# A change to a kernel

A Trainium2 kernel in raw Bass for eight cores. Each change is traced through the code before it is run; then its result is given, and at the end why.

## The inputs

From the reference program:

~~~python
D_MODEL = 1024
BATCH = 8
SEQ = 4096
DEPTH = 1
CTX_LEN = 256
GRID_W = 64
EPS = 1e-6
CHUNK = 128
A_GROUPS = 8
A_WIDTH = 1024
A_GROUP_DIM = A_WIDTH // A_GROUPS
N_HEADS = 16
N_KV_HEADS = 4
HEAD_DIM = 64
B_WIDTH = N_HEADS * HEAD_DIM
KV_WIDTH = N_KV_HEADS * HEAD_DIM
WINDOW = 128
BLOCK = 128
ROPE_BASE = 10000.0
N_EXPERTS = 16
CAPACITY_FACTOR = 2
D_EXPERT = 2048
OFF_U = 0
OFF_VA = OFF_U + A_WIDTH
OFF_Q = OFF_VA + A_WIDTH
OFF_K = OFF_Q + B_WIDTH
OFF_VB = OFF_K + KV_WIDTH
OFF_GATE = OFF_VB + KV_WIDTH
IN_COLS = OFF_GATE + 2 * D_MODEL
def setup_inputs(seed: int = 0) -> dict:
    key = jax.random.key(seed)
    ks = jax.random.split(key, 24)
    f32 = jnp.float32
    D = D_MODEL
    def nrm(k, shape, s):
        return jax.random.normal(k, shape, f32) * s
    return {
        "x": nrm(ks[0], (BATCH, SEQ, D), 1.0),
        "c": nrm(ks[1], (BATCH, D), 1.0),
        "ctx": nrm(ks[2], (BATCH, CTX_LEN, D), 1.0),
        "c_ctx": nrm(ks[3], (D,), 1.0),
        "w_ada": nrm(ks[4], (DEPTH, D, 6 * D), 0.3 * D ** -0.5),
        "b_ada": nrm(ks[5], (DEPTH, 6 * D), 0.02),
        "norm1_g": 1.0 + nrm(ks[6], (DEPTH, D), 0.05),
        "w_in": nrm(ks[7], (DEPTH, D, IN_COLS), D ** -0.5),
        "b_merge_gate": nrm(ks[8], (DEPTH, 2 * D), 0.02),
        "gmlp_ln_g": 1.0 + nrm(ks[9], (DEPTH, A_WIDTH), 0.05),
        "gmlp_ln_b": nrm(ks[10], (DEPTH, A_WIDTH), 0.02),
        "w_spatial": nrm(ks[11], (DEPTH, A_GROUPS, CHUNK, CHUNK), CHUNK ** -0.5),
        "b_spatial": nrm(ks[12], (DEPTH, A_GROUPS, CHUNK), 0.02),
        "attn_sink": nrm(ks[13], (DEPTH, N_HEADS), 0.5),
        "w_proj_a": nrm(ks[14], (DEPTH, A_WIDTH, D), A_WIDTH ** -0.5),
        "w_proj_b": nrm(ks[15], (DEPTH, B_WIDTH, D), B_WIDTH ** -0.5),
        "w_out": nrm(ks[16], (DEPTH, D, D), D ** -0.5),
        "norm2_g": 1.0 + nrm(ks[17], (DEPTH, D), 0.05),
        "w_router": nrm(ks[18], (DEPTH, D, N_EXPERTS), D ** -0.5),
        "w_exp_gate": nrm(ks[19], (DEPTH, N_EXPERTS, D, D_EXPERT), D ** -0.5),
        "w_exp_up": nrm(ks[20], (DEPTH, N_EXPERTS, D, D_EXPERT), D ** -0.5),
        "w_exp_down": nrm(ks[21], (DEPTH, N_EXPERTS, D_EXPERT, D), D_EXPERT ** -0.5),
        "final_g": 1.0 + nrm(ks[22], (D,), 0.05),
    }
~~~

## The kernel

This version passes the check below. Parts that the changes do not touch are left out, as marked.

~~~python
import numpy as np
from contextlib import ExitStack
import concourse.bass as bass
import concourse.mybir as mybir
from concourse.bass_utils import run_bass_kernel_spmd
F32 = mybir.dt.float32
BF16 = mybir.dt.bfloat16
I32 = mybir.dt.int32
AF = mybir.ActivationFunctionType
ALU = mybir.AluOpType
AX = mybir.AxisListType
D = 1024
L = 4096
NT = 32
CTX = 256
NE = 16
CAP = 512
# ... lines 18 to 22 left out
        self.sem = sem
        self.n = 0
    def inc(self, inst):
        self.n += 1
        return inst.then_inc(self.sem, 1)
def _build():
    nc = bass.Bass("TRN2", target_bir_lowering=False)
    pe, act, dve, pool, sp = nc.tensor, nc.scalar, nc.vector, nc.gpsimd, nc.sync
    KIN = "ExternalInput"
    def din(name, shape, dt=F32):
        return nc.dram_tensor(name, list(shape), dt, kind=KIN).ap()
    x_d = din("x", [L, D])
    ctx_d = din("ctx", [CTX, D])
    cc_d = din("cc", [128, 8, 2])
    wada_d = din("w_ada", [D, 6 * D])
    badafp_d = din("bada_fp", [128, 16])
    badabc_d = din("bada_bc", [128, 4 * D])
    n1g_d = din("n1g_fp", [128, 8])
    n2g_d = din("n2g_bc", [128, D])
    fg_d = din("fg_bc", [128, D])
    lng_d = din("lng_bc", [128, D])
    lnb_d = din("lnb_bc", [128, D])
    bmg_d = din("bmg_bc", [128, 2 * D])
    wsT_d = din("wsT", [128, 8, 128])
    wsP_d = din("wsP", [128, 8, 128])
    bs_d = din("bs_pg", [128, 8])
    sink_d = din("sink_bc", [128, 16])
    wr_d = din("wr", [128, 8, NE])
    win_d = din("w_in", [D, 5632])
    wpa_d = din("w_proj_a", [D, D])
    wpb_d = din("w_proj_b", [D, D])
    wout_d = din("w_out", [D, D])
    weg_d = din("w_exp_gate", [NE, D, DE])
    weu_d = din("w_exp_up", [NE, D, DE])
    wed_d = din("w_exp_down", [NE, DE, D])
    cos_d = din("rope_cos", [128, NT, 2, 16])
    sin_d = din("rope_sin", [128, NT, 2, 16])
# ... lines 60 to 67 stand in the diff
    h2_d = nc.dram_tensor("h2_s", [L, D], BF16, kind="Internal").ap()
    aff_d = nc.dram_tensor("aff_s", [L, NE], F32, kind="Internal").ap()
    wg_s = nc.dram_tensor("wg_s", [NE, 4, 128, 8, 512], BF16, kind="Internal").ap()
    wu_s = nc.dram_tensor("wu_s", [NE, 4, 128, 8, 512], BF16, kind="Internal").ap()
    wd_s = nc.dram_tensor("wd_s", [NE, 128, 16, D], BF16, kind="Internal").ap()
    g1_s = nc.dram_tensor("g1_s", [128, D], F32, kind="Internal").ap()
    sem = nc.alloc_semaphore
    V = Own(sem("dve_own"))
    A = Own(sem("act_own"))
    def rows(t):
        return slice(t * 128, (t + 1) * 128)
    def half(h):
        return slice(h * 512, (h + 1) * 512)
    def join(engines, targets):
        for e in engines:
            for s, v in targets:
                e.wait_ge(s, v)
    def dve_rstd(st, ci, co, n=1, sc=8):
        v = st[:, sc:sc + n]
        ti = st[:, sc + n:sc + 2 * n].bitcast(I32)
        tt = st[:, sc + 2 * n:sc + 3 * n]
        y = st[:, co:co + n]
        V.inc(dve.tensor_scalar(out=v, in0=st[:, ci:ci + n], scalar1=1.0 / D, scalar2=EPS, op0=ALU.mult, op1=ALU.add))
        V.inc(dve.tensor_single_scalar(out=ti, in_=v.bitcast(I32), scalar=1, op=ALU.arith_shift_right)
              ._wait_ge(V.sem, V.n))
        V.inc(dve.tensor_scalar(out=y.bitcast(I32), in0=ti, scalar1=-1.0, scalar2=float(0x5f3759df), op0=ALU.mult,
                                op1=ALU.add)._wait_ge(V.sem, V.n))
        for _ in range(3):
            V.inc(dve.tensor_tensor(out=tt, in0=y, in1=y, op=ALU.mult)._wait_ge(V.sem, V.n))
            V.inc(dve.tensor_tensor(out=tt, in0=tt, in1=v, op=ALU.mult)._wait_ge(V.sem, V.n))
            V.inc(dve.tensor_scalar(out=tt, in0=tt, scalar1=-0.5, scalar2=1.5, op0=ALU.mult, op1=ALU.add)
                  ._wait_ge(V.sem, V.n))
            V.inc(dve.tensor_tensor(out=y, in0=y, in1=tt, op=ALU.mult)._wait_ge(V.sem, V.n))
# ... lines 101 to 112 left out
    def pool_cast_to(upto):
        while cast_n[0] < min(upto, 160):
            ex, j = divmod(cast_n[0], 10)
            if j < 8:
                u = j // 2
                src, dst = (wgv, wg_s) if j % 2 == 0 else (wuv, wu_s)
                i = pool.dma_start(out=dst[ex, u], in_=src[ex, :, :, u * 512:(u + 1) * 512])
            else:
                c = slice((j - 8) * 8, (j - 7) * 8)
# ... lines 122 to 124 left out
    with ExitStack() as top:
        uniq = [0]
        def sb(stack, name, shape, dt=F32):
            uniq[0] += 1
            return stack.enter_context(nc.sbuf_tensor("s%d_%s" % (uniq[0], name), list(shape), dt))
        ident_f = sb(top, "ident_f", [128, 128])
        ident_b = sb(top, "ident_b", [128, 128], BF16)
        A1 = sb(top, "A1", [128, 8, 2])
        B1 = sb(top, "B1", [128, 8, 2])
# ... lines 134 to 140 stand in the diff
        ps = [top.enter_context(nc.psum_tensor("ps%d" % i, [128, 512], F32)) for i in range(8)]
        def bank_b(i):
            return ps[i][:].bitcast(BF16)
        p1w = ExitStack()
        w1 = sb(p1w, "w1", [128, 8, 3072], BF16)
        wpa = sb(p1w, "wpa", [128, 8, D], BF16)
        wsT = sb(p1w, "wsT", [128, 8, 128], BF16)
        s_w1 = sem("w1_loaded")
        def pool_w1():
# ... lines 150 to 168 left out
        with ExitStack() as ph:
# ... lines 170 to 182 left out
            def stage0_sp():
                sp.dma_start(out=ident_f[:], in_=ident_d).then_inc(s_ident, 16)
                for dst, src in ((cc, cc_d), (bada_fp, badafp_d), (bada_bc, badabc_d), (n1g, n1g_d), (n2g, n2g_d)):
                    sp.dma_start(out=dst[:], in_=src).then_inc(s_c0, 16)
# ... lines 187 to 212 left out
            def stage0_dve():
# ... lines 214 to 218 left out
                for k in range(8):
                    dve.tensor_copy(out=sc_rep[:, k, :], in_=sc[:, k, 0:1].to_broadcast([128, 128])).then_inc(s_screp, 1)
# ... lines 221 to 232 left out
                V.inc(dve.tensor_tensor(out=A1[:], in0=A1[:], in1=n1g[:].unsqueeze(2).to_broadcast([128, 8, 2]),
                                        op=ALU.mult)._wait_ge(V.sem, V.n))
# ... lines 235 to 237 left out
                V.inc(dve.tensor_tensor(out=A2_bc[:], in0=A2_bc[:], in1=n2g[:], op=ALU.mult)._wait_ge(V.sem, V.n))
# ... lines 239 to 252 left out
        with ExitStack() as ph:
# ... lines 254 to 277 left out
            def stage1_sp():
                join([sp], end0)
                for dst, src in ((wsP, wsP_d), (bs, bs_d), (lng, lng_d), (lnb, lnb_d), (bga, bmg_d[:, 0:D])):
                    sp.dma_start(out=dst[:], in_=src).then_inc(s_c1, 16)
# ... lines 282 to 290 left out
            def act_square(t):
# ... lines 292 to 294 left out
                act.activation(out=xhats[t % 2][:], in_=xts[t % 3][:], func=AF.Square,
                               accum_out=sm[t % 3][:, 0:1]).then_inc(s_psq, 1)
            def act_T(t, g):
# ... lines 298 to 300 left out
                for j in range(4):
                    k = 4 * g + j
                    i = act.activation(out=hTs[t % 2][:, k, :], in_=ps[g][:, j * 128:(j + 1) * 128], func=AF.Identity,
                                       bias=B1[:, k, 0:1], scale=A1[:, k, 0:1])
                i.then_inc(s_aact, 1)
            def act_v(t, h):
# ... lines 307 to 309 left out
                act.activation(out=vs[:, half(h)], in_=ps[2 + h][:], func=AF.Gelu_apprx_tanh,
                               accum_out=sm[t % 3][:, 2 + h:3 + h]).then_inc(s_aact, 1)
            def act_vsq(t):
                act.wait_ge(s_adve, 3 * t + 1)
                act.wait_ge(s_aact, 9 * t + 4)
                act.activation(out=junk[:], in_=vs[:], func=AF.Square, bias=sm[t % 3][:, 4:5],
                               accum_out=sm[t % 3][:, 5:6]).then_inc(s_aact, 1)
# ... lines 317 to 321 left out
            def act_ga(t, h):
                act.wait_ge(s_adve, 3 * t + 2 + h)
                act.activation(out=gas[t % 3][:, half(h)], in_=gas[t % 3][:, half(h)], func=AF.Tanh,
                               scale=0.5).then_inc(s_aact, 1)
            def act_yaT(t, g):
# ... lines 327 to 329 left out
                act.activation(out=yaT[:, 4 * g:4 * g + 4, :].rearrange("p a b -> p (a b)"), in_=bank_b(6 + g)[:, 0:512],
                               func=AF.Copy).then_inc(s_cact, 1)
# ... lines 332 to 428 left out
            def dve_pro(t):
                st = sm[t % 3]
# ... lines 431 to 433 left out
                dve.tensor_scalar(out=xhats[t % 2][:], in0=xts[t % 3][:], scalar1=st[:, 1:2], scalar2=None,
                                  op0=ALU.mult).then_inc(s_px, 1)
            def dve_ln(t):
                st = sm[t % 3]
# ... lines 438 to 440 left out
                dve.tensor_scalar(out=st[:, 4:5], in0=st[:, 4:5], scalar1=-1.0 / D, scalar2=None,
                                  op0=ALU.mult).then_inc(s_adve, 1)
# ... lines 443 to 450 left out
            def dve_mix(t, h):
# ... lines 452 to 454 left out
                dve.tensor_tensor(out=t1[:, half(h)], in0=ps[4 + h][:], in1=lng[:, half(h)], op=ALU.mult).then_inc(s_bdve, 1)
# ... lines 456 to 459 left out
                dve.tensor_tensor(out=yas[t % 2][:, half(h)], in0=t1[:, half(h)], in1=us[t % 2][:, half(h)],
                                  op=ALU.mult).then_inc(s_bdve, 1)
            def dve_ma(t, h):
# ... lines 463 to 466 left out
                dve.scalar_tensor_tensor(out=mas[t % 2][:, half(h)], in0=gas[t % 3][:, half(h)], scalar=1.0,
                                         in1=ps[6 + h][:], op0=ALU.add, op1=ALU.mult).then_inc(s_cdve, 1)
            def dve_ga(t, h):
# ... lines 470 to 472 left out
                dve.tensor_tensor(out=gas[t % 3][:, half(h)], in0=ps[2 + h][:], in1=bga[:, half(h)],
                                  op=ALU.add).then_inc(s_adve, 1)
# ... lines 475 to 533 left out
        s_3pe, s_3act, s_3dve = sem("rt_pe"), sem("rt_act"), sem("rt_dve")
# ... lines 535 to 537 left out
        NC_ = 2
        with ExitStack() as ph:
# ... lines 540 to 573 left out
            lg = sb(ph, "lg", [128, NE])
            lg2 = sb(ph, "lg2", [128, NE])
# ... lines 576 to 596 left out
            def sp_x2(n):
# ... lines 598 to 602 left out
                src = ctx_d[rows(n), :] if n < NC_ else x_d[rows(n - NC_), :]
# ... lines 604 to 638 left out
            def take(which, banks, s, v):
# ... lines 640 to 814 left out
            def act_sq2(n):
# ... lines 816 to 818 left out
                act.activation(out=xhats[n % 2][:], in_=xts[n % 2][:], func=AF.Square,
                               accum_out=smA[n % 3][:, 0:1]).then_inc(s_2sq, 1)
            def act_T2(n, g):
# ... lines 822 to 831 left out
                for j in range(4):
                    k = 4 * g + j
                    i = act.activation(out=hT[:, k, :], in_=ps[qb(n, g)][:, j * 128:(j + 1) * 128], func=AF.Identity,
                                       bias=B1[:, k, col:col + 1], scale=A1[:, k, col:col + 1])
                i.then_inc(s_qact, 1)
            def act_q(t, h):
# ... lines 838 to 841 left out
                act.activation(out=qsb[:, half(h)], in_=ps[qb(n, 2 + h)][:], func=AF.Copy).then_inc(s_qact, 1)
            def act_kv(n):
# ... lines 844 to 857 left out
                act.activation(out=qsb[:, 1024:1280], in_=KV[:, 0:256], func=AF.Copy).then_inc(s_qact, 1)
                act.activation(out=Vd[:, :, 0:64], in_=KV[:, 256:512].rearrange("p (h d) -> p h d", h=4),
                               func=AF.Copy).then_inc(s_qact, 1)
            def act_KT(n):
# ... lines 862 to 866 left out
                act.activation(out=KT[:].rearrange("p a b -> p (a b)"), in_=bank_b(qb(n, 3 if ctx else 5))[0:64, 0:512],
                               func=AF.Copy).then_inc(s_qact, 1)
            def act_QT(t, h4):
# ... lines 870 to 873 left out
                act.activation(out=QTs[t % 3][:, h4 * 4:h4 * 4 + 4, :].rearrange("p a b -> p (a b)"),
                               in_=bank_b(qb(n, 6 + h4))[0:64, 0:512], func=AF.Copy).then_inc(s_qact, 1)
# ... lines 876 to 881 left out
            def act_exp(t, kvh, i):
# ... lines 883 to 885 left out
                act.activation(out=PTs[(kvh % 2) * 5 + i][:], in_=ps[s_bank(t, use_qk(t, kvh, i))][:], func=AF.Exp,
                               scale=0.125).then_inc(s_exp, 1)
            def act_ybT(t, g):
# ... lines 889 to 892 left out
                act.activation(out=ybTs[t % 2][:, 4 * g:4 * g + 4, :].rearrange("p a b -> p (a b)"),
                               in_=bank_b(s_bank(t, 4 * nk + 4 + g))[:, 0:512], func=AF.Copy).then_inc(s_tya, 1)
            def act_gb(t, h):
                act.wait_ge(s_2dve, 8 * t + 1 + h)
                act.activation(out=gb[:, half(h)], in_=gb[:, half(h)], func=AF.Tanh, scale=0.5).then_inc(s_2act, 1)
            def act_mgT(t, g):
# ... lines 899 to 901 left out
                act.activation(out=mgT[:, 4 * g:4 * g + 4, :].rearrange("p a b -> p (a b)"), in_=bank_b(6 + g)[:, 0:512],
                               func=AF.Copy).then_inc(s_2act, 1)
            def act_x1sq(t):
# ... lines 905 to 908 left out
                act.activation(out=h2fs[t % 2][:], in_=xres[:], func=AF.Square,
                               accum_out=smBs[t % 2][:, 2:3]).then_inc(s_2act, 1)
            def act_h2T(t, g):
# ... lines 912 to 914 left out
                act.activation(out=h2T[:, 4 * g:4 * g + 4, :].rearrange("p a b -> p (a b)"), in_=ps[7][:],
                               func=AF.Copy).then_inc(s_3act, 1)
            def act_rexp(t):
                act.wait_ge(s_3dve, 3 * t + 1)
                act.activation(out=lg[:], in_=ps[7][:, 0:NE], func=AF.Exp, bias=smBs[t % 2][:, 4:5],
                               accum_out=smBs[t % 2][:, 5:6]).then_inc(s_3act, 1)
# ... lines 921 to 972 left out
            def dve_pro2(n):
                st = smA[n % 3]
# ... lines 975 to 977 left out
                dve.tensor_scalar(out=xhats[n % 2][:], in0=xts[n % 2][:], scalar1=st[:, 1:2], scalar2=None,
                                  op0=ALU.mult).then_inc(s_2px, 1)
# ... lines 980 to 987 left out
            def dve_rope(t, j):
# ... lines 989 to 995 left out
                dve.tensor_tensor(out=tv[0], in0=x1, in1=cb, op=ALU.mult).then_inc(s_rdve, 1)
# ... lines 997 to 1000 left out
                dve.tensor_tensor(out=d1, in0=tv[0], in1=tv[1], op=ALU.subtract).then_inc(s_rdve, 1)
                dve.tensor_tensor(out=tv[3], in0=x2, in1=cb, op=ALU.mult).then_inc(s_rdve, 1)
                dve.wait_ge(s_rdve, base + 3)
                dve.wait_ge(s_rpool, pb + 2)
                dve.tensor_tensor(out=d2, in0=tv[2], in1=tv[3], op=ALU.add).then_inc(s_rdve, 1)
            def dve_QT(t, h4):
# ... lines 1007 to 1010 left out
                dve.tensor_copy(out=QTs[t % 3][:, h4 * 4:h4 * 4 + 4, :].rearrange("p a b -> p (a b)"),
                                in_=bank_b(qb(n, 6 + h4))[0:64, 0:512]).then_inc(s_qdve, 1)
            def dve_mask(t, kvh, i):
                mi = keys(t)[i][2]
                if mi is not None:
                    pt = PTs[(kvh % 2) * 5 + i]
                    dve.wait_ge(s_exp, sc_at(t, kvh, i))
                    dve.tensor_tensor(out=pt[:], in0=pt[:], in1=mask[:, mi, :], op=ALU.mult).then_inc(s_msk, 1)
            def dve_yb(t, kvh):
# ... lines 1020 to 1026 left out
                V.inc(dve.reciprocal(out=den[:, 4:8], in_=den[:, 0:4])._wait_ge(V.sem, V.n))
# ... lines 1028 to 1030 left out
                dve.tensor_tensor(out=yb[:, kvh * 256:(kvh + 1) * 256].rearrange("p (r d) -> p r d", r=4),
                                  in0=ov[:, :, 0:64], in1=den[:, 4:8].unsqueeze(2).to_broadcast([128, 4, 64]),
                                  op=ALU.mult).then_inc(s_yb, 1)
            def dve_gb(t, h):
# ... lines 1035 to 1037 left out
                dve.tensor_tensor(out=gb[:, half(h)], in0=ps[6][:], in1=bgb[:, half(h)], op=ALU.add).then_inc(s_2dve, 1)
            def dve_mg(t, h):
# ... lines 1040 to 1043 left out
                dve.scalar_tensor_tensor(out=h2fs[t % 2][:, half(h)], in0=gb[:, half(h)], scalar=1.0, in1=ps[6 + h][:],
                                         op0=ALU.add, op1=ALU.mult).then_inc(s_2dve, 1)
            def dve_x1(t, h):
                dve.wait_ge(s_2pe, 8 * t + 7 + h)
                dve.wait_ge(s_xres, 16 * (t + 1))
                dve.tensor_tensor(out=xres[:, half(h)], in0=ps[6 + h][:], in1=xres[:, half(h)],
                                  op=ALU.add).then_inc(s_2dve, 1)
            def dve_h2(t):
                st = smBs[t % 2]
                dve.wait_ge(s_2act, 5 * t + 5)
                dve_rstd(st, 2, 3)
                dve.wait_ge(V.sem, V.n)
                dve.scalar_tensor_tensor(out=h2fs[t % 2][:], in0=xres[:], scalar=st[:, 3:4], in1=A2_bc[:], op0=ALU.mult,
                                         op1=ALU.mult).then_inc(s_2dve, 1)
                dve.wait_ge(s_2dve, 8 * t + 7)
                dve.tensor_tensor(out=h2fs[t % 2][:], in0=h2fs[t % 2][:], in1=B2_bc[:], op=ALU.add).then_inc(s_2dve, 1)
            def dve_route(t):
                st = smBs[t % 2]
                dve.wait_ge(s_3pe, 3 * t + 3)
                V.inc(dve.tensor_reduce(out=st[:, 4:5], in_=ps[7][:, 0:NE], axis=AX.X, op=ALU.max))
                dve.wait_ge(V.sem, V.n)
                dve.tensor_scalar(out=st[:, 4:5], in0=st[:, 4:5], scalar1=-1.0, scalar2=None,
                                  op0=ALU.mult).then_inc(s_3dve, 1)
# ... lines 1067 to 1078 stand in the diff
                        11: (3, 0), 12: (3, 1), 13: (3, 2)}
                if r in plan:
                    kvh, p = plan[r]
                    for i in ((0, 1), (2, 3), (4,))[p]:
                        if i < nk:
                            dve_mask(t, kvh, i)
                elif r in (6, 10, 14, 15):
                    dve_yb(t, (6, 10, 14, 15).index(r))
            def stage2_dve():
                join([dve], end1)
                for k in range(8):
# ... lines 1090 to 1092 left out
                    dve.scalar_tensor_tensor(out=wo[:, k, :], in0=xts[k % 2][:], scalar=0.5, in1=g1_bc[:], op0=ALU.mult,
                                             op1=ALU.mult).then_inc(s_wo, 1)
# ... lines 1095 to 1132 left out
            def pool_rope(t, j):
# ... lines 1134 to 1138 left out
                pool.tensor_tensor(out=tv[1], in0=x2, in1=sn, op=ALU.mult).then_inc(s_rpool, 1)
                pool.tensor_tensor(out=tv[2], in0=x1, in1=sn, op=ALU.mult).then_inc(s_rpool, 1)
            def pool_mg(t, h):
# ... lines 1142 to 1145 left out
                pool.tensor_tensor(out=mgb[:, half(h)], in0=h2fs[t % 2][:, half(h)], in1=mat[:, half(h)],
                                   op=ALU.add).then_inc(s_2pool, 1)
# ... lines 1148 to 1152 left out
            def stage2_pool():
                join([pool], end1)
# ... lines 1155 to 1170 left out
                        pool_rope(i, 2)
                    if 0 <= i - 3 < NT:
                        pool_h2b(i - 3)
                pool_cast_to(160)
            stage2_sp()
            stage2_pe()
            stage2_act()
            stage2_dve()
            stage2_pool()
# ... lines 1180 to 1314 stand in the diff
        s_xe = [sem("xe%d_gathered" % i) for i in range(2)]
        s_ag = [sem("affg%d_gathered" % i) for i in range(3)]
        s_xt_pe, s_xt_act, s_xt_dve = sem("xeT_pe"), sem("xeT_act"), sem("xeT_dve")
        s_gu, s_silu2, s_prod = sem("gate_up_pe"), sem("silu_done"), sem("prod_done")
        s_dn, s_ysc, s_yg2 = sem("down_pe"), sem("y_scaled"), sem("y_gated")
        s_ysb = [sem("ysb%d_scattered" % i) for i in range(4)]
        with ExitStack() as ph:
            wgu = [sb(ph, "wgu%d" % i, [128, 2, 8, 512], BF16) for i in range(4)]
            wd = [sb(ph, "wd%d" % i, [128, 16, D], BF16) for i in range(2)]
# ... lines 1324 to 1335 left out
            def sp_wd(ex):
                if ex >= 2:
                    sp.wait_ge(s_dn, 8 * (ex - 1))
                for hh in range(2):
                    c = slice(hh * 8, (hh + 1) * 8)
                    sp.dma_start(out=wd[ex % 2][:, c, :], in_=wd_s[ex][:, c, :]).then_inc(s_wd[ex % 2], 16)
            def stage4_sp():
                join([sp], end3)
# ... lines 1344 to 1365 left out
            def pool_scatter(ex):
# ... lines 1367 to 1369 left out
                for c in range(4):
                    pool.wait_ge(s_yg2, 8 * ex + 2 * c + 2)
                    ix = bass.IndirectOffsetOnAxis(ap=idx_i[:, ex, c:c + 1], axis=0)
                    pool.indirect_dma_start(out=acc_d, out_offset=ix, in_=ysb[c][:], in_offset=None,
                                            compute_op=ALU.add).then_inc(s_ysb[c], 16)
# ... lines 1375 to 1424 left out
            def act_y(ex, c, h):
# ... lines 1426 to 1430 left out
                act.activation(out=ysb[c][:, half(h)], in_=ps[2 * c + h][:], func=AF.Copy,
                               scale=affg[ex % 3][c][:, ex:ex + 1]).then_inc(s_ysc, 1)
            def stage4_act():
                join([act], end3)
                for ex in range(NE):
                    for k in (0, 2, 4, 6):
                        act.wait_ge(s_xt_pe, 8 * ex + k + 1)
                        act.activation(out=xeT[:, k, :], in_=bank_b(k)[:, 0:512], func=AF.Copy).then_inc(s_xt_act, 1)
# ... lines 1439 to 1446 left out
            def stage4_dve():
                join([dve], end3)
                for ex in range(NE):
                    for k in (1, 3, 5, 7):
                        dve.wait_ge(s_xt_pe, 8 * ex + k + 1)
                        dve.tensor_copy(out=xeT[:, k, :], in_=bank_b(k)[:, 0:512]).then_inc(s_xt_dve, 1)
                    for fc in range(16):
                        dve.wait_ge(s_gu, 32 * ex + 2 * fc + 2)
                        dve.wait_ge(s_silu2, 16 * ex + fc + 1)
                        dve.tensor_tensor(out=hTm[:, fc, :], in0=ps[(2 * fc + 1) % 8][:], in1=sg[fc % 2][:],
                                          op=ALU.mult).then_inc(s_prod, 1)
                    for c in range(4):
                        for h in range(2):
                            dve.wait_ge(s_ysc, 8 * ex + 2 * c + h + 1)
                            dve.tensor_tensor(out=ysb[c][:, half(h)], in0=ysb[c][:, half(h)], in1=g2_bc[:, half(h)],
                                              op=ALU.mult).then_inc(s_yg2, 1)
# ... lines 1463 to 1472 left out
        with ExitStack() as ph:
# ... lines 1474 to 1493 left out
            def stage5_act():
                join([act], end4)
                for t in range(NT):
# ... lines 1497 to 1502 left out
                    act.activation(out=junk[:], in_=xin[t % (2 * G)][:], func=AF.Square,
                                   accum_out=sm[g % 2][:, j:j + 1]).then_inc(s_5sq, 1)
            def stage5_dve():
                join([dve], end4)
                dve.wait_ge(s_fg, 16)
                for g in range(NT // G):
# ... lines 1509 to 1511 left out
                    for j in range(G):
# ... lines 1513 to 1515 left out
                        dve.scalar_tensor_tensor(out=xo[t % (2 * G)][:], in0=xin[t % (2 * G)][:],
                                                 scalar=sm[g % 2][:, G + j:G + j + 1], in1=fg[:], op0=ALU.mult,
                                                 op1=ALU.mult).then_inc(s_5out, 1)
# ... lines 1519 to 1523 left out
def _consts():
    c = {}
    tok = np.arange(128)[:, None] + 128 * np.arange(NT)[None, :]
    row = (tok // 64).astype(np.float64)
    col = (tok % 64).astype(np.float64)
    fr = 10000.0 ** (-np.arange(0, 32, 2, dtype=np.float64) / 32)
    ang = np.stack([row[..., None] * fr, col[..., None] * fr], axis=2)
    c["rope_cos"] = np.cos(ang).astype(np.float32)
    c["rope_sin"] = np.sin(ang).astype(np.float32)
    j = np.arange(128)[:, None]
    i = np.arange(128)[None, :]
    m0 = (j >= i).astype(np.float32)
    m1 = (j <= i).astype(np.float32)
# ... lines 1537 to 1544 stand in the diff
    bc = lambda v: np.ascontiguousarray(np.broadcast_to(np.asarray(v, np.float32)[None, :], (128, v.shape[-1])))
    fp = lambda v: np.ascontiguousarray(np.asarray(v, np.float32).reshape(-1, 128).T)
    shared = {}
    b_ada = np.asarray(inp["b_ada"], np.float32)[0]
    shared["w_ada"] = f(inp["w_ada"][0])
    shared["bada_fp"] = fp(b_ada[:2 * D])
    shared["bada_bc"] = bc(b_ada[2 * D:])
    shared["n1g_fp"] = fp(np.asarray(inp["norm1_g"])[0])
    shared["n2g_bc"] = bc(np.asarray(inp["norm2_g"])[0])
    shared["fg_bc"] = bc(np.asarray(inp["final_g"]))
# ... lines 1555 to 1557 left out
    ws = np.asarray(inp["w_spatial"], np.float32)[0]
    shared["wsT"] = np.ascontiguousarray(ws.transpose(2, 0, 1))
    shared["wsP"] = np.ascontiguousarray(ws.transpose(1, 0, 2))
    shared["bs_pg"] = np.ascontiguousarray(np.asarray(inp["b_spatial"], np.float32)[0].T)
    shared["sink_bc"] = bc(np.asarray(inp["attn_sink"])[0])
    wr = np.asarray(inp["w_router"], np.float32)[0]
# ... lines 1564 to 1572 left out
    x = np.asarray(inp["x"], np.float32)
    c = np.asarray(inp["c"], np.float32)
# ... lines 1575 to 1592 left out
~~~

## The check

Each version is built for the chip and then run in the instruction-level simulator with its race detector on. The run must end, and the outputs must be finite and agree with the reference within bounds. A version can fail by a data race, a semaphore race, a deadlock, NaN or inf, wrong values, a read of memory that it has not written, or a refusal by the build. The simulator fills memory that was never written with NaN and refuses most reads of bytes that still belong to an earlier tile.

## Change 1, to the kernel above

~~~diff
--- before.py
+++ after.py
@@ -60,8 +60,12 @@
     mask_d = din("masks", [128, 2, 512])
     ident_d = din("ident", [128, 128])
     iota_d = din("iota", [128, 128])
-    pidx_d = din("pidx", [128, 1])
-    tri_d = din("tri", [128, 128])
+    tri_d = din("tri_incl", [128, 128])
+    trit_d = din("tri_tiles", [32, 128])
+    bones_d = din("block_ones", [128, 128])
+    bbelow_d = din("block_below", [128, 128])
+    c128_d = din("c128", [128, 1])
+    rc_d = din("rank_of", [128, 5])
     y_d = nc.dram_tensor("y", [L, D], F32, kind="ExternalOutput").ap()
     ma_d = nc.dram_tensor("ma_s", [L, D], F32, kind="Internal").ap()
     acc_d = nc.dram_tensor("acc_s", [L, D], F32, kind="Internal").ap()
@@ -134,7 +138,7 @@
         A2_bc = sb(top, "A2_bc", [128, D])
         B2_bc = sb(top, "B2_bc", [128, D])
         g2_bc = sb(top, "g2_bc", [128, D])
-        aff_all = sb(top, "aff_all", [128, NT, NE])
+        aff_all = sb(top, "aff_all", [128, 4, 8, NE])
         idx_i = sb(top, "idx_i", [128, NE, 4], I32)
         ones_f = sb(top, "ones_f", [128, 128])
         ones_b = sb(top, "ones_b", [128, 128], BF16)
@@ -1067,12 +1071,12 @@
                 dve.wait_ge(s_3act, 3 * t + 3)
                 V.inc(dve.reciprocal(out=st[:, 6:7], in_=st[:, 5:6]))
                 dve.wait_ge(V.sem, V.n)
-                dve.tensor_scalar(out=aff_all[:, t, :], in0=lg[:], scalar1=st[:, 6:7], scalar2=None,
+                dve.tensor_scalar(out=aff_all[:, t % 4, t // 4, :], in0=lg[:], scalar1=st[:, 6:7], scalar2=None,
                                   op0=ALU.mult).then_inc(s_3dve, 1)
                 dve.wait_ge(s_3dve, 3 * t + 2)
                 if t >= 1:
                     dve.wait_ge(s_aff, 16 * t)
-                dve.tensor_copy(out=lg2[:], in_=aff_all[:, t, :]).then_inc(s_3dve, 1)
+                dve.tensor_copy(out=lg2[:], in_=aff_all[:, t % 4, t // 4, :]).then_inc(s_3dve, 1)
             def dve_attn(t, r):
                 nk = nkeys(t)
                 plan = {0: (0, 0), 1: (0, 1), 2: (0, 2), 3: (1, 0), 4: (1, 1), 5: (1, 2), 7: (2, 0), 8: (2, 1), 9: (2, 2),
@@ -1180,135 +1184,211 @@
             end2 = [(s_3pe, 3 * NT), (s_2pe, 8 * NT), (s_3act, 3 * NT), (s_tya, 2 * NT), (s_3dve, 3 * NT), (s_2pool, 3 * NT),
                     (s_acc, 16 * NT), (s_h2, 16 * NT), (s_aff, 16 * NT)]
         s_c3 = sem("stage3_consts")
-        s_cnt = sem("count_matmul")
-        s_cs = sem("count_scan")
-        s_pos = sem("position_matmul")
-        s_posr = sem("position_read")
-        s_onehot = sem("onehot_ready")
-        s_ixpe = sem("index_matmul")
-        s_ixadd = sem("index_added")
+        s_tpe, s_tact, s_tdve = sem("affT_pe"), sem("affT_act"), sem("affT_dve")
+        s_cand, s_cnt, s_lo = sem("candidate_counted"), sem("count_matmul"), sem("search_step")
+        s_need = sem("need_matmul")
+        s_sel = sem("chosen_ready")
+        s_spe, s_rep_d, s_rep_a = sem("chosenT_pe"), sem("rep_dve"), sem("rep_act")
+        s_tot, s_totsb, s_ex, s_g = sem("totals_pe"), sem("totals_read"), sem("before_pe"), sem("indicator_ready")
+        s_cs, s_csa, s_csd = sem("ranks_pe"), sem("ranks_act"), sem("ranks_dve")
+        s_o, s_oread_a, s_oread_d, s_tt = sem("rows_pe"), sem("rows_act"), sem("rows_dve"), sem("tile_no_pe")
         s_idx = sem("index_ready")
         with ExitStack() as ph:
-            lo = sb(ph, "lo", [128, NE])
-            mid = sb(ph, "mid", [128, NE])
-            cmp_ = sb(ph, "cmp", [128, NT, NE])
-            cnt = sb(ph, "cnt", [128, NE])
-            pred = sb(ph, "pred", [128, NE])
-            tq = sb(ph, "tq", [128, NE])
-            selb = sb(ph, "selb", [128, NT, NE], BF16)
-            csf = sb(ph, "csf", [128, NT, NE])
-            csb = sb(ph, "csb", [128, NT, NE], BF16)
+            bones = sb(ph, "bones", [128, 128])
+            bbelow = sb(ph, "bbelow", [128, 128])
             tri_f = sb(ph, "tri_f", [128, 128])
             tri_b = sb(ph, "tri_b", [128, 128], BF16)
+            ntri_b = sb(ph, "ntri_b", [128, 128], BF16)
+            trit_f = sb(ph, "trit_f", [32, 128])
+            trit_b = sb(ph, "trit_b", [32, 128], BF16)
             iota = sb(ph, "iota", [128, 128])
-            pidx = sb(ph, "pidx", [128, 1])
-            pos = sb(ph, "pos", [128, NT, NE])
-            posi = sb(ph, "posi", [128, NT, NE], I32)
-            clo_i = sb(ph, "clo_i", [128, NT, NE], I32)
-            chi_i = sb(ph, "chi_i", [128, NT, NE], I32)
-            clo = sb(ph, "clo", [128, NT, NE])
-            chi = sb(ph, "chi", [128, NT, NE])
-            As = [sb(ph, "A%d" % i, [128, NE, 128], BF16) for i in range(3)]
-            Bs = [sb(ph, "B%d" % i, [128, NE, 4], BF16) for i in range(2)]
-            Rs = [sb(ph, "R%d" % i, [128, NE, 8], BF16) for i in range(2)]
-            idxs = sb(ph, "idxs", [128, NE, 8])
+            c128 = sb(ph, "c128", [128, 1])
+            rc = sb(ph, "rc", [128, 5])
+            affT = sb(ph, "affT", [128, 512])
+            ones512 = sb(ph, "ones512", [128, 512], BF16)
+            hit = sb(ph, "hit", [128, 512], BF16)
+            gt = sb(ph, "gt", [128, 512], BF16)
+            eq = sb(ph, "eq", [128, 512], BF16)
+            eqcs = sb(ph, "eqcs", [128, 512])
+            take = sb(ph, "take", [128, 512], BF16)
+            chosen = sb(ph, "chosen", [128, 512], BF16)
+            lo = sb(ph, "lo", [128, 1])
+            cand = sb(ph, "cand", [128, 1])
+            cnt = sb(ph, "cnt", [128, 1])
+            tq = sb(ph, "tq", [128, 1])
+            cgt = sb(ph, "cgt", [128, 1])
+            need = sb(ph, "need", [128, 1])
+            rep = sb(ph, "rep", [128, NE, 4, 32], BF16)
+            prv = sb(ph, "prv", [128, NE, 4, 32], BF16)
+            tot = sb(ph, "tot", [32, NE], BF16)
+            thr = sb(ph, "thr", [128, NE])
+            ind = sb(ph, "ind", [128, NE, 128], BF16)
+            rank = sb(ph, "rank", [128, NE, 128], BF16)
+            junk_a = sb(ph, "junk_a", [128, 512], BF16)
+            junk_d = sb(ph, "junk_d", [128, 3, 512], BF16)
+            below = sb(ph, "below", [128, NE, 4])
+            tno = sb(ph, "tno", [128, NE, 4])
             idxf = sb(ph, "idxf", [128, NE, 4])
-            fl = "p t e -> p (t e)"
-            def ix_view(t):
-                return ps[2 + t % 4][:, 0:NE * 8].rearrange("p (e c) -> p e c", e=NE)
-            def stage3_sp():
-                join([sp], end2)
-                for dst, src in ((tri_f, tri_d), (iota, iota_d), (pidx, pidx_d)):
-                    sp.dma_start(out=dst[:], in_=src).then_inc(s_c3, 16)
+            def stage3_act_loads():
+                join([act], end2)
+                for dst, src in ((bones, bones_d), (bbelow, bbelow_d), (tri_f, tri_d), (trit_f, trit_d), (iota, iota_d),
+                                 (c128, c128_d), (rc, rc_d)):
+                    act.dma_start(out=dst[:], in_=src).then_inc(s_c3, 16)
             def stage3_pe():
                 join([pe], end2)
+                for j in range(4):
+                    i = pe.transpose(ps[0][:, j * 128:(j + 1) * 128], aff_all[:, j].rearrange("p b e -> p (b e)"), ident_f[:])
+                i.then_inc(s_tpe, 1)
+                pe.wait_ge(s_c3, 112)
                 for it in range(NBIS):
-                    pe.wait_ge(V.sem, cnt_at[it])
-                    pe.matmul(ps[it % 2][:, 0:NE], ones_f[:], cnt[:], start=True, stop=True).then_inc(s_cnt, 1)
-                pe.wait_ge(s_cs, 1)
-                pe.matmul(ps[0][:], tri_b[:], selb[:].rearrange(fl), start=True, stop=False)
-                pe.matmul(ps[0][:], ones_b[:], csb[:].rearrange(fl), start=False, stop=True).then_inc(s_pos, 1)
-                for t in range(NT):
-                    pe.wait_ge(s_onehot, t + 1)
-                    if t >= 4:
-                        pe.wait_ge(s_ixadd, t - 3)
+                    pe.wait_ge(s_cand, it + 1)
+                    pe.matmul(ps[1][:, 0:1], bones[:], cnt[:], start=True, stop=True).then_inc(s_cnt, 1)
+                pe.wait_ge(V.sem, cgt_at[0])
+                pe.matmul(ps[1][:, 0:1], bones[:], cgt[:], start=True, stop=False)
+                pe.wait_ge(V.sem, eqcs_at[0])
+                pe.matmul(ps[1][:, 0:1], bbelow[:], eqcs[:, 511:512], start=False, stop=True).then_inc(s_need, 1)
+                pe.wait_ge(s_sel, 1)
+                for j in range(4):
+                    i = pe.transpose(bank_b(0)[:, j * 128:(j + 1) * 128], chosen[:, j * 128:(j + 1) * 128], ident_b[:])
+                i.then_inc(s_spe, 1)
+                pe.wait_ge(s_rep_d, 1)
+                for ex in range(NE):
+                    i = pe.matmul(ps[2][0:32, ex:ex + 1], rep[:, ex, 0, :], ones_b[:, 0:1], start=True, stop=True)
+                i.then_inc(s_tot, 1)
+                pe.wait_ge(s_rep_a, 1)
+                pe.wait_ge(s_rep_d, 2)
+                for g in range(4):
+                    for ex in range(4 * g, 4 * g + 4):
+                        o = ps[4 + g][:, (ex % 4) * 128:(ex % 4 + 1) * 128]
+                        pe.matmul(o, rep[:, ex].rearrange("p c t -> p (c t)"), tri_b[:], start=True, stop=False)
+                        i = pe.matmul(o, prv[:, ex].rearrange("p c t -> p (c t)"), ntri_b[:], start=False, stop=True)
+                    i.then_inc(s_cs, 1)
+                    if g == 0:
+                        pe.wait_ge(s_totsb, 1)
+                        pe.matmul(ps[2][:, 256:256 + NE], trit_b[:], tot[:], start=True, stop=True).then_inc(s_ex, 1)
+                pe.wait_ge(s_g, 1)
+                for c in range(4):
                     for ex in range(NE):
-                        i = pe.matmul(ix_view(t)[:, ex, :], As[t % 3][:, ex, :], Rs[t % 2][:, ex, :], start=True, stop=True)
-                    i.then_inc(s_ixpe, 1)
-            cnt_at = []
-            def dve_bisect(it):
-                V.inc(dve.tensor_scalar(out=mid[:], in0=lo[:], scalar1=2.0 ** (-(it + 1)), scalar2=None, op0=ALU.add)
-                      ._wait_ge(V.sem, V.n))
-                V.inc(dve.tensor_tensor(out=cmp_[:], in0=aff_all[:], in1=mid[:].unsqueeze(1).to_broadcast([128, NT, NE]),
-                                        op=ALU.is_ge)._wait_ge(V.sem, V.n))
-                V.inc(dve.tensor_reduce(out=cnt[:], in_=cmp_[:].rearrange("p t e -> p e t"), axis=AX.X, op=ALU.add)
-                      ._wait_ge(V.sem, V.n))
-                cnt_at.append(V.n)
+                        i = pe.matmul(ps[3][:, 4 * ex + c:4 * ex + c + 1], ind[32 * c:32 * c + 32, ex, :],
+                                      ones_b[32 * c:32 * c + 32, 0:1], start=True, stop=True, tile_position=(32 * c, 0))
+                i.then_inc(s_tt, 1)
+                pe.wait_ge(s_csa, 2)
+                pe.wait_ge(s_csd, 2)
+                for n in range(16):
+                    g, c = n // 4, n % 4
+                    if n >= 4:
+                        pe.wait_ge(*rows_read(n - 4))
+                    for ex in range(4 * g, 4 * g + 4):
+                        i = pe.matmul(ps[4 + n % 4][:, (ex % 4) * 128:(ex % 4 + 1) * 128], ind[32 * c:32 * c + 32, ex, :],
+                                      rank[32 * c:32 * c + 32, ex, :], start=True, stop=True, tile_position=(32 * c, 0))
+                    i.then_inc(s_o, 1)
+            def rows_read(n):
+                return (s_oread_a, n // 4 + 1) if n % 4 == 3 else (s_oread_d, 3 * (n // 4) + n % 4 + 1)
+            cgt_at, eqcs_at = [], []
+            def dve_search(it):
+                V.inc(dve.tensor_single_scalar(out=cand[:].bitcast(I32), in_=lo[:].bitcast(I32), scalar=1 << (29 - it),
+                                               op=ALU.bitwise_or)._wait_ge(V.sem, V.n))
+                dve.wait_ge(V.sem, V.n)
+                dve.tensor_scalar(out=hit[:], in0=affT[:], scalar1=cand[:, 0:1], scalar2=None, op0=ALU.is_ge, op1=ALU.add,
+                                  accum_out=cnt[:]).then_inc(s_cand, 1)
                 dve.wait_ge(s_cnt, it + 1)
-                V.inc(dve.tensor_scalar(out=pred[:], in0=ps[it % 2][:, 0:NE], scalar1=float(CAP) - 0.5, scalar2=None,
-                                        op0=ALU.is_ge))
-                V.inc(dve.tensor_tensor(out=tq[:], in0=mid[:], in1=pred[:], op=ALU.mult)._wait_ge(V.sem, V.n))
+                V.inc(dve.scalar_tensor_tensor(out=tq[:], in0=ps[1][:, 0:1], scalar=float(CAP) - 0.5, in1=cand[:],
+                                               op0=ALU.is_ge, op1=ALU.mult))
                 V.inc(dve.tensor_tensor(out=lo[:], in0=lo[:], in1=tq[:], op=ALU.max)._wait_ge(V.sem, V.n))
-            def dve_positions():
-                V.inc(dve.tensor_tensor(out=cmp_[:], in0=aff_all[:], in1=lo[:].unsqueeze(1).to_broadcast([128, NT, NE]),
-                                        op=ALU.is_ge)._wait_ge(V.sem, V.n))
-                V.inc(dve.tensor_copy(out=selb[:], in_=cmp_[:])._wait_ge(V.sem, V.n))
-                V.inc(dve.memset(csf[:, 0, :], 0.0))
-                for t in range(1, NT):
-                    V.inc(dve.tensor_tensor(out=csf[:, t, :], in0=csf[:, t - 1, :], in1=cmp_[:, t - 1, :], op=ALU.add)
-                          ._wait_ge(V.sem, V.n))
-                dve.wait_ge(V.sem, V.n)
-                dve.tensor_copy(out=csb[:], in_=csf[:]).then_inc(s_cs, 1)
-                dve.wait_ge(s_pos, 1)
-                V.inc(dve.tensor_scalar(out=cmp_[:], in0=cmp_[:], scalar1=-8192.0, scalar2=8192.0, op0=ALU.mult, op1=ALU.add))
-                V.inc(dve.tensor_tensor(out=pos[:].rearrange(fl), in0=ps[0][:], in1=cmp_[:].rearrange(fl), op=ALU.add)
-                      ._wait_ge(V.sem, V.n))
-                V.inc(dve.tensor_copy(out=posi[:], in_=pos[:])._wait_ge(V.sem, V.n))
-                V.inc(dve.tensor_single_scalar(out=clo_i[:], in_=posi[:], scalar=7, op=ALU.arith_shift_right)
-                      ._wait_ge(V.sem, V.n))
-                V.inc(dve.tensor_single_scalar(out=chi_i[:], in_=posi[:], scalar=127, op=ALU.bitwise_and))
-                dve.wait_ge(V.sem, V.n)
-                V.inc(dve.tensor_copy(out=clo[:], in_=clo_i[:]))
-                V.inc(dve.tensor_copy(out=chi[:], in_=chi_i[:]))
-            def dve_onehot(t):
-                if t >= 3:
-                    dve.wait_ge(s_ixpe, t - 2)
-                V.inc(dve.tensor_tensor(out=As[t % 3][:], in0=chi[:, t, :].unsqueeze(2).to_broadcast([128, NE, 128]),
-                                        in1=iota[:].unsqueeze(1).to_broadcast([128, NE, 128]), op=ALU.is_equal))
-                V.inc(dve.tensor_tensor(out=Bs[t % 2][:], in0=clo[:, t, :].unsqueeze(2).to_broadcast([128, NE, 4]),
-                                        in1=iota[:, 0:4].unsqueeze(1).to_broadcast([128, NE, 4]), op=ALU.is_equal))
-                dve.wait_ge(V.sem, V.n)
-                if t >= 2:
-                    dve.wait_ge(s_ixpe, t - 1)
-                V.inc(dve.tensor_scalar(out=Rs[t % 2][:, :, 0:4], in0=Bs[t % 2][:], scalar1=float(t), scalar2=None,
-                                        op0=ALU.mult))
-                dve.wait_ge(V.sem, V.n)
-                dve.tensor_scalar(out=Rs[t % 2][:, :, 4:8], in0=Bs[t % 2][:], scalar1=pidx[:, 0:1], scalar2=None,
-                                  op0=ALU.mult).then_inc(s_onehot, 1)
-                dve.wait_ge(s_ixpe, t + 1)
-                if t >= 1:
-                    dve.wait_ge(s_ixadd, t)
-                dve.tensor_tensor(out=idxs[:], in0=ix_view(t), in1=idxs[:], op=ALU.add).then_inc(s_ixadd, 1)
+            def dve_choose():
+                dve.wait_ge(V.sem, V.n)
+                V.inc(dve.tensor_scalar(out=gt[:], in0=affT[:], scalar1=lo[:, 0:1], scalar2=None, op0=ALU.is_gt, op1=ALU.add,
+                                        accum_out=cgt[:]))
+                cgt_at.append(V.n)
+                V.inc(dve.tensor_scalar(out=eq[:], in0=affT[:], scalar1=lo[:, 0:1], scalar2=None, op0=ALU.is_equal))
+                dve.wait_ge(V.sem, V.n)
+                V.inc(dve.tensor_tensor_scan(out=eqcs[:], data0=ones512[:], data1=eq[:], initial=0.0, op0=ALU.mult,
+                                             op1=ALU.add))
+                eqcs_at.append(V.n)
+                dve.wait_ge(s_need, 1)
+                V.inc(dve.tensor_scalar(out=need[:], in0=ps[1][:, 0:1], scalar1=-1.0, scalar2=float(CAP), op0=ALU.mult,
+                                        op1=ALU.add))
+                dve.wait_ge(V.sem, V.n)
+                V.inc(dve.scalar_tensor_tensor(out=take[:], in0=eqcs[:], scalar=need[:, 0:1], in1=eq[:], op0=ALU.is_le,
+                                               op1=ALU.mult))
+                dve.wait_ge(V.sem, V.n)
+                dve.tensor_tensor(out=chosen[:], in0=take[:], in1=gt[:], op=ALU.add).then_inc(s_sel, 1)
+            def chosen_T(c):
+                return bank_b(0)[:, 0:512].rearrange("p (j b e) -> p e b j", j=4, b=8, e=NE)
+            def rep_view(t_, c):
+                return t_[:, :, c, :].rearrange("p e (b j) -> p e b j", b=8, j=4)
             def stage3_dve():
                 join([dve], end2)
-                dve.wait_ge(s_c3, 48)
+                V.inc(dve.memset(lo[:], 0.0))
+                V.inc(dve.memset(ones512[:], 1.0))
+                V.inc(dve.memset(prv[:, :, :, 0], 0.0))
+                dve.wait_ge(s_tpe, 1)
+                dve.tensor_copy(out=affT[:], in_=ps[0][:]).then_inc(s_tdve, 1)
+                dve.wait_ge(s_c3, 112)
                 V.inc(dve.tensor_copy(out=tri_b[:], in_=tri_f[:]))
-                V.inc(dve.memset(lo[:], 0.0))
+                V.inc(dve.tensor_scalar(out=ntri_b[:], in0=tri_f[:], scalar1=-1.0, scalar2=1.0, op0=ALU.mult, op1=ALU.add))
+                V.inc(dve.tensor_copy(out=trit_b[:], in_=trit_f[:]))
+                dve.wait_ge(s_tdve, 1)
                 for it in range(NBIS):
-                    dve_bisect(it)
-                dve_positions()
-                V.inc(dve.memset(idxs[:], 0.0))
-                dve.wait_ge(V.sem, V.n)
-                for t in range(NT):
-                    dve_onehot(t)
-                dve.wait_ge(s_ixadd, NT)
-                V.inc(dve.scalar_tensor_tensor(out=idxf[:], in0=idxs[:, :, 0:4], scalar=128.0, in1=idxs[:, :, 4:8],
-                                               op0=ALU.mult, op1=ALU.add))
+                    dve_search(it)
+                dve_choose()
+                dve.wait_ge(s_spe, 1)
+                dve.tensor_copy(out=rep_view(rep, 0), in_=chosen_T(0)).then_inc(s_rep_d, 1)
+                dve.wait_ge(s_tot, 1)
+                dve.tensor_copy(out=tot[:], in_=ps[2][0:32, 0:NE]).then_inc(s_totsb, 1)
+                dve.wait_ge(V.sem, V.n)
+                dve.tensor_copy(out=prv[:, :, :, 1:32], in_=rep[:, :, 0, 0:31].unsqueeze(2).to_broadcast([128, NE, 4, 31])
+                                )._wait_ge(s_rep_d, 1).then_inc(s_rep_d, 1)
+                dve.wait_ge(s_ex, 1)
+                V.inc(dve.tensor_scalar(out=thr[:], in0=ps[2][:, 256:256 + NE], scalar1=c128[:, 0:1], scalar2=None,
+                                        op0=ALU.subtract))
+                dve.wait_ge(V.sem, V.n)
+                dve.tensor_tensor(out=ind[:], in0=iota[:].unsqueeze(1).to_broadcast([128, NE, 128]),
+                                  in1=thr[:].unsqueeze(2).to_broadcast([128, NE, 128]), op=ALU.is_ge).then_inc(s_g, 1)
+                for g in (1, 3):
+                    dve.wait_ge(s_cs, g + 1)
+                    dve.tensor_copy(out=rank[:, 4 * g:4 * g + 4, :].rearrange("p e t -> p (e t)"),
+                                    in_=ps[4 + g][:]).then_inc(s_csd, 1)
+                for n in range(16):
+                    g, c = n // 4, n % 4
+                    if c == 3:
+                        continue
+                    dve.wait_ge(s_o, n + 1)
+                    for ex in range(4 * g, 4 * g + 4):
+                        w = slice((ex % 4) * 128, (ex % 4 + 1) * 128)
+                        i = dve.tensor_scalar(out=junk_d[:, c, w], in0=ps[4 + n % 4][:, w], scalar1=rc[:, c:c + 1],
+                                              scalar2=None, op0=ALU.is_le, op1=ALU.add, accum_out=below[:, ex, c:c + 1])
+                    i.then_inc(s_oread_d, 1)
+                dve.wait_ge(s_oread_a, 4)
+                V.inc(dve.tensor_scalar(out=below[:, :, 3], in0=below[:, :, 3], scalar1=0.5, scalar2=64.0, op0=ALU.mult,
+                                        op1=ALU.add))
+                dve.wait_ge(s_tt, 1)
+                V.inc(dve.tensor_scalar(out=tno[:].rearrange("p e c -> p (e c)"), in0=ps[3][:, 0:64], scalar1=128.0,
+                                        scalar2=-128.0, op0=ALU.mult, op1=ALU.add))
+                dve.wait_ge(s_oread_d, 12)
+                dve.wait_ge(V.sem, V.n)
+                V.inc(dve.tensor_tensor(out=idxf[:], in0=tno[:], in1=below[:], op=ALU.add))
                 dve.wait_ge(V.sem, V.n)
                 dve.tensor_copy(out=idx_i[:], in_=idxf[:]).then_inc(s_idx, 1)
-            stage3_sp()
+            def stage3_act():
+                act.wait_ge(s_rep_d, 1)
+                act.activation(out=rep[:, :, 1:4, :], in_=rep[:, :, 0, :].unsqueeze(2).to_broadcast([128, NE, 3, 32]),
+                               func=AF.Copy).then_inc(s_rep_a, 1)
+                for g in (0, 2):
+                    act.wait_ge(s_cs, g + 1)
+                    act.activation(out=rank[:, 4 * g:4 * g + 4, :].rearrange("p e t -> p (e t)"), in_=ps[4 + g][:],
+                                   func=AF.Copy).then_inc(s_csa, 1)
+                for g in range(4):
+                    act.wait_ge(s_o, 4 * g + 4)
+                    for ex in range(4 * g, 4 * g + 4):
+                        w = slice((ex % 4) * 128, (ex % 4 + 1) * 128)
+                        i = act.activation(out=junk_a[:, w], in_=ps[7][:, w], func=AF.Sign, scale=-1.0, bias=rc[:, 4:5],
+                                           accum_out=below[:, ex, 3:4])
+                    i.then_inc(s_oread_a, 1)
+            stage3_act_loads()
             stage3_dve()
             stage3_pe()
+            stage3_act()
             end3 = [(s_idx, 1), (s_acc, 16 * NT), (s_h2, 16 * NT), (s_aff, 16 * NT)]
         s_wgu = [sem("wgu%d_loaded" % i) for i in range(4)]
         s_wd = [sem("wd%d_loaded" % i) for i in range(2)]
@@ -1537,8 +1617,14 @@
     c["masks"] = np.stack([np.tile(m0, (1, 4)), np.tile(m1, (1, 4))], axis=1).astype(np.float32)
     c["ident"] = np.eye(128, dtype=np.float32)
     c["iota"] = np.tile(np.arange(128, dtype=np.float32)[None, :], (128, 1))
-    c["pidx"] = np.arange(128, dtype=np.float32)[:, None].copy()
-    c["tri"] = (j < i).astype(np.float32)
+    c["tri_incl"] = (j <= i).astype(np.float32)
+    p = np.arange(128)
+    c["tri_tiles"] = (np.arange(32)[:, None] < (p % 32)[None, :]).astype(np.float32)
+    same = (p[:, None] % NE) == (p[None, :] % NE)
+    c["block_ones"] = same.astype(np.float32)
+    c["block_below"] = (same & (p[:, None] // NE < p[None, :] // NE)).astype(np.float32)
+    c["c128"] = (128.0 * (p // 32))[:, None].astype(np.float32)
+    c["rank_of"] = np.stack([p, p + 128, p + 256, p + 384, p + 384.5], axis=1).astype(np.float32)
     return c
 def _prep_inputs(inp):
     f = lambda a: np.ascontiguousarray(np.asarray(a, dtype=np.float32))
~~~

### Trace

1. The hunks in order.
 - Inputs: `pidx` and `tri` give way to `tri_incl`, `tri_tiles`, `block_ones`, `block_below`, `c128`, `rank_of`.
 - `aff_all` becomes `[128, 4, 8, NE]`; `dve_route` writes and reads `[:, t % 4, t // 4, :]`.
 - Stage 3 is rewritten: new semaphores, ACT loads, a bit search on `affT`, transposes in bank 0, counts in bank 1, totals in bank 2, tile numbers in bank 3, ranks and rows in banks 4 to 7.
 - `_consts` makes the new arrays.

2. Layout. Tile t sits at j = t % 4, b = t // 4. `pe.transpose(ps[0][:, j*128:...], aff_all[:, j]...)` puts tile 4b+j on partition 16b+e, columns 128j onward. t=0 gives b=0, j=0; t=17 gives b=4, j=1; t=31 gives b=7, j=3. Each partition holds 512 contiguous tokens. `p % NE` and `p // NE` in the block matrices match.

3. Loads. Seven DMAs of 16 make 112, and both PE and DVE wait for 112. ACT itself never waits on `s_c3` but reads `rc[:, 4:5]`. Its first compute waits `s_rep_d` 1, which DVE posts after waiting for 112. Ordered. ACT joins `end2` before issuing the loads, so stage 2 buffers are done.

4. Search. it=0: `cand` is `lo | 1<<29`; `hit` waits for it, writes `cnt`, and sets `s_cand` 1. PE writes `ps[1][:, 0:1]`, `s_cnt` 1; DVE forms `tq`, then `lo`. At it=1 the new `cand` waits on V.sem past `tq` and `lo`, and `s_cand` 2 follows it, so bank 1 and `cnt` are not overwritten early. Bits 29 to 0 span positive floats below 2. `NBIS` is left out; above 30 the shift would be negative, and that cannot be settled from the printed lines.

5. Is `cgt_at` filled before PE uses it? `stage3_dve()` is called before `stage3_pe()`, so yes. The `need` group opens with `cgt` (start) and closes with `eqcs[:, 511:512]`; no other matmul uses bank 1 between them. `need` = 512 − (greater + equal in earlier blocks), and `eqcs <= need` picks the first ties. All counts are exact in fp32.

6. Does `take = sb(...)` break the stage 2 function `take`? The stage 2 emitters have run before the rebinding; a later use is not printed.

7. Chosen flags. `chosen` transposes overwrite bank 0 after `s_sel`, later than DVE's `affT` copy. `chosen_T` splits `(j b e)` into e, b, j, and `rep_view` stores at 4b+j, the tile number. ACT writes `rep[:, :, 1:4]` while PE and DVE read `rep[:, :, 0]`: disjoint bytes. `prv` column 0 comes from the memset and columns 1:32 from the copy that raises `s_rep_d` to 2; PE waits for 2.

8. Arithmetic of ranks. Bank 4+g receives C_t(i) + N_{t-1} − C_{t-1}(i), at most 128, exact in bf16. `thr` is before(t) − 128c, and `ind` marks tiles with before(t) ≤ slot. The product sums to before(T) + C_T(i). Counting values ≤ slot gives the position; the Sign form gives 2·below − 128, which 0.5 and 64 undo. The tile count times 128 less 128 gives the base. The values are right.

9. Is there a cycle? PE: totals, `s_rep_a` 1, `s_rep_d` 2, g=0, `s_totsb`, `s_ex`, g=1..3, `s_g`. DVE: `s_tot`, `tot`, `prv`, `s_ex`, `thr`, `ind`, then `s_cs` 2 and 4. ACT takes `s_cs` 1 and 3. Every wait has a producer ahead of it.

10. Row loop. n=0..3 use banks 4..7 after `s_csa` 2 and `s_csd` 2. n=4 waits `s_oread_d` 1; n=7 waits `s_oread_a` 1; n=15 waits `rows_read(11)`, `s_oread_a` 3. DVE posts 12 in total, ACT 4. `junk_d[:, c, w]` is rewritten only after `s_o` for n+4, which PE posts after the read of n. `junk_a` is ordered likewise. Row tile c always meets bank 4+c, since n % 4 = c: no two row tiles share a bank there.

11. Tile numbers. The lines are `pe.matmul(ps[3][:, 4 * ex + c:4 * ex + c + 1], ind[32 * c:32 * c + 32, ex, :], ..., tile_position=(32 * c, 0))`, with c outside and ex inside. c=0, ex=15 writes bank 3 column 60 from row tile 0. The next matmul, c=1, ex=0, writes bank 3 column 1 from row tile 32. Both have M=128, so all four quadrants are shared. Does anything order them? Nothing stands between: the only increment is `i.then_inc(s_tt, 1)` after all 64, and no wait lies inside the loop. The same switch happens at c=2 and c=3.

12. Does queue order suffice? The Trainium skill's TensorE page says that tiles on different row groups run concurrently, starting about 4 ns apart. Its statement that matmuls finish in program order speaks of completion, not of exclusive bank access. The PSUM page says different row tiles cannot access one PSUM bank at the same time and that software must synchronise them, with wrong sums seen at one or two columns. Disjoint columns do not help, because the conflict is per bank and quadrant. This is a PSUM bank conflict not ordered by any semaphore.

13. Remaining. `below[:, :, 3]` is touched by DVE after `s_oread_a` 4; `idxf` waits `s_oread_d` 12 and V.sem; `s_idx` then covers all of stage 3 for `end3`. SBUF use in this phase is only tens of KiB. Partition start 96 is an allowed row tile position.

14. Weighing. Arithmetic, slots and semaphore counts close. The one fault found is bank 3, written back to back by row tiles 0, 32, 64 and 96 with no wait. Whether the simulator treats two TensorE row tiles as unordered decides it; if it keeps the queue in strict order, the version passes. The forecast is a bank conflict, held with moderate confidence.

Verdict before the run: it fails with a data race (chance of passing: 45 in 100).

### Result

The version failed with a data race.

~~~text
PsumBankConflict: PSUM bank conflict (core 0): PE WRITE(ps3) and the earlier PE WRITE(ps3) both use PSUM bank 3, partitions 0-31, and nothing orders them: the earlier instruction is PE instruction #10537 and engine PE is only synchronized with PE instructions through #10497. PSUM collision: two Tensor Engine matmuls from different row tiles (stationary operands at SBUF partitions 0 and 32, tiling mode 32x128) write the same PSUM bank quadrant (partitions 0-127 and 0-127) without ordering. The PE array runs different row tiles of one tiling mode concurrently; on trn2 this is NRT error 1004 (PSUM_COLLISION) at 4 or more fp32 columns per matmul and silently wrong sums at 1-2 columns.
Prior Instruction I-27557 :  PE Matmult out=[dt.float32@ps3_set+60:[[512, 128], [1, 1]]] in=[dt.bfloat16@s11_ones_b_set:[[128, 32], [1, 1]], dt.bfloat16@s154_ind_set+1920:[[2048, 32], [1, 128]]] start_tensor_calc=True stop_tensor_calc=True tile_size=(32, 128) tile_position=(0, 0) 
Current Instruction I-27558 :  PE Matmult out=[dt.float32@ps3_set+1:[[512, 128], [1, 1]]] in=[dt.bfloat16@s11_ones_b_set+4096:[[128, 32], [1, 1]], dt.bfloat16@s154_ind_set+65536:[[2048, 32], [1, 128]]] start_tensor_calc=True stop_tensor_calc=True tile_size=(32, 128) tile_position=(32, 0) 
~~~

## Trying a fix

Step 11 found this fault: I-27557 writes `ps3` column 60 for `c=0`, `ex=15`, and I-27558 writes column 1 for `c=1`, `ex=0`. A completion wait is needed wherever `c` changes; the row loop already gives each row tile its own bank.

~~~diff
--- before.py
+++ after.py
@@ -1269,8 +1269,10 @@
                 pe.wait_ge(s_g, 1)
                 for c in range(4):
+                    if c:
+                        pe.wait_ge(s_tt, c)
                     for ex in range(NE):
                         i = pe.matmul(ps[3][:, 4 * ex + c:4 * ex + c + 1], ind[32 * c:32 * c + 32, ex, :],
                                       ones_b[32 * c:32 * c + 32, 0:1], start=True, stop=True, tile_position=(32 * c, 0))
-                i.then_inc(s_tt, 1)
+                    i.then_inc(s_tt, 1)
                 pe.wait_ge(s_csa, 2)
                 pe.wait_ge(s_csd, 2)
@@ -1363,5 +1365,5 @@
                 V.inc(dve.tensor_scalar(out=below[:, :, 3], in0=below[:, :, 3], scalar1=0.5, scalar2=64.0, op0=ALU.mult,
                                         op1=ALU.add))
-                dve.wait_ge(s_tt, 1)
+                dve.wait_ge(s_tt, 4)
                 V.inc(dve.tensor_scalar(out=tno[:].rearrange("p e c -> p (e c)"), in0=ps[3][:, 0:64], scalar1=128.0,
                                         scalar2=-128.0, op0=ALU.mult, op1=ALU.add))
~~~

Each group of 16 matmuls posts `s_tt` on its last one, and PE waits for that count before the next row tile writes bank 3. The DVE read of `ps[3]` now needs 4, which PE reaches without any later DVE or ACT work, so no cycle arises. The row loop keeps row tile `c` in bank 4+c. The remaining risk is a fault hidden behind this one in the row loop or the index arithmetic; none shows in the printed lines. Chance of passing: 86 in 100.

The patched version passed the check.

The run confirms that one completion wait per change of `c` removes the conflict and that no second fault lay behind it in the simulator; the patched version was not run on a chip. The patch cures the fault and keeps the rewritten stage 3, apart from where `s_tt` is raised, PE's new waits for it and the count that DVE waits for. In this loop, each row tile now waits for the one before it to complete. Another mend would be one bank per row tile: DVE has read banks 0 to 2 before `s_g`.

## Why change 1 failed

The deciding rule is the one on the Trainium skill's PSUM page: different row tiles may not write one bank and quadrant at the same time, and software must order them. Before the change, stage 3's matmuls contracted over all 128 partitions, so no row tiles ran side by side and queue order was enough. A chip would be harmed too: silently wrong sums are reported at one or two columns, and these matmuls write one.

The trace in hindsight. The forecast of a failure was right, though held at 45 in 100 for passing. Steps 11 and 12 decided it. The doubt left in step 14, whether the simulator keeps two row tiles in strict queue order, is settled: it does not. Step 10's reading that n % 4 = c gives each row tile its own bank in the row loop agrees with the patched version, which leaves that loop alone and passes. Step 4 left `NBIS` open because its line is not printed, and step 6 could not see later uses of `take`; the patched version shows no trouble from either.

To carry over. When a change splits the contraction into row tiles, list the PSUM bank and quadrants each row tile writes. Where two different row tiles of one tiling mode write the same bank and quadrant, require a completion wait or an explicit drain between them, or move one to another bank or quadrant; disjoint columns and queue order do not suffice.
